# A change to a kernel

A Trainium2 kernel in Tile for eight cores. Each change is traced through the code before it is run; then its result is given, and at the end why.

## The inputs

From the reference program:

~~~python
D_MODEL = 1024
BATCH = 1
SEQ = 256
DEPTH = 4
HEAD_DIM = 64
N_HEADS = D_MODEL // HEAD_DIM
D_FF = 2816
NORM_EPS = 1e-6
N_MIXERS = 3
REL_BUCKETS = 32
REL_MAX_DIST = 1024
QBLK = 128
A_KV_HEADS = 2
A_WINDOW = 128
B_KV_GROUPS = 4
CMP_LEN = 32
CMP_STRIDE = 16
CMP_HIDDEN = 256
SLC_BLK = 64
SLC_TOPK = 16
B_WINDOW = 512
B_QCHUNK = 128
MOBA_BLK = 256
MOBA_TOPK = 3
MOBA_QCHUNK = 64
NEG = -1e30
TINY = 1e-30
A_IN = N_HEADS * HEAD_DIM + 2 * A_KV_HEADS * HEAD_DIM
B_IN = N_HEADS * HEAD_DIM + 6 * B_KV_GROUPS * HEAD_DIM + 3 * N_HEADS
C_IN = 3 * N_HEADS * HEAD_DIM
N_A_LAYERS = (DEPTH + 2) // 3
N_B_LAYERS = (DEPTH + 1) // 3
N_C_LAYERS = DEPTH // 3
kernel_name = "hybrid_swa_nsa_moba_macaron"
_drawn_inputs = setup_float32
def setup_float32(seed: int = 0) -> dict:
    key = jax.random.key(0)
    ks = jax.random.split(key, 16)
    f32 = jnp.float32
    hd = N_HEADS * HEAD_DIM
    def nrm(k, shape, fan_in):
        return jax.random.normal(k, shape, f32) * fan_in ** -0.5
    return {
        "x": jax.random.normal(ks[0], (BATCH, SEQ, D_MODEL), f32),
        "rel_bias": 0.5 * jax.random.normal(ks[1], (REL_BUCKETS, N_HEADS), f32),
        "norm_g": 1.0 + 0.05 * jax.random.normal(ks[2], (DEPTH, 6, D_MODEL), f32),
        "ffn_w_in": nrm(ks[3], (DEPTH, 2, D_MODEL, 2 * D_FF), D_MODEL),
        "ffn_w_out": nrm(ks[4], (DEPTH, 2, D_FF, D_MODEL), D_FF),
        "a_w_in": nrm(ks[5], (N_A_LAYERS, D_MODEL, A_IN), D_MODEL),
        "a_w_out": nrm(ks[6], (N_A_LAYERS, hd, D_MODEL), hd),
        "a_sinks": jax.random.normal(ks[7], (N_A_LAYERS, N_HEADS), f32),
        "b_w_in": nrm(ks[8], (N_B_LAYERS, D_MODEL, B_IN), D_MODEL),
        "b_w_out": nrm(ks[9], (N_B_LAYERS, hd, D_MODEL), hd),
        "b_cmp_pos": 0.5 * jax.random.normal(ks[10], (N_B_LAYERS, 2, CMP_LEN, HEAD_DIM), f32),
        "b_cmp_w1": nrm(ks[11], (N_B_LAYERS, 2, CMP_LEN * HEAD_DIM, CMP_HIDDEN), CMP_LEN * HEAD_DIM),
        "b_cmp_w2": nrm(ks[12], (N_B_LAYERS, 2, CMP_HIDDEN, HEAD_DIM), CMP_HIDDEN),
        "c_w_in": nrm(ks[13], (N_C_LAYERS, D_MODEL, C_IN), D_MODEL),
        "c_w_out": nrm(ks[14], (N_C_LAYERS, hd, D_MODEL), hd),
    }
def setup_float32(seed=0):
    import zlib
    import numpy as np
    out = dict(_drawn_inputs(seed))
    spreads = {}
    factors = {}
    for name, (base, spread) in spreads.items():
        noise = np.random.default_rng([zlib.crc32(name.encode()), seed]).standard_normal(out[name].shape)
        drawn = base * np.exp(spread * noise) if base else spread * noise
        out[name] = __import__('jax').numpy.asarray(drawn.astype(out[name].dtype))
    for name, factor in factors.items():
        out[name] = (out[name] * factor).astype(out[name].dtype)
    return out
def setup_inputs():
    return {k: jnp.asarray(v).astype(jnp.bfloat16) for k, v in setup_float32(0).items()}
~~~

## The kernel

This version passes the check below.

~~~python
import numpy as np
import ml_dtypes
import concourse.bass as bass
import concourse.tile as tile
from concourse import mybir
BF = mybir.dt.bfloat16
F32 = mybir.dt.float32
I32 = mybir.dt.int32
ACT = mybir.ActivationFunctionType
ALU = mybir.AluOpType
AX = mybir.AxisListType
GROUPS = [list(range(8))]
NEG = -1e30
EPS = 1e-6
D = 1024
FF = 2816
FC = FF // 8
DEPTH = 4
MAGIC = 1597163007.0
RC0, RC1, RC2 = 1.91755947, -1.33602820, 0.418452658
BUCKET_STARTS = [(i, i) for i in range(17)] + [
    (21, 17), (27, 18), (35, 19), (46, 20), (59, 21), (77, 22), (99, 23),
    (128, 24), (166, 25), (216, 26),
]
def input_shard_spec():
    return {}
def _bucket_of(dist):
    b = 0
    for start, bucket in BUCKET_STARTS:
        if dist >= start:
            b = bucket
    return b
def _constants():
    ident = np.eye(128, dtype=np.float32)
    flip = np.eye(128, dtype=np.float32)[::-1].copy()
    onehot = np.zeros((128, 768), dtype=np.float32)
    for variant, window in ((0, 128), (1, 512)):
        for n in range(383):
            dist = n - 127
            col = variant * 384 + n
            if dist < 0 or dist >= window:
                onehot[32, col] = NEG
            else:
                onehot[_bucket_of(dist), col] = 1.0
    cmp_mask = np.zeros((128, 32), dtype=np.float32)
    for half in range(2):
        for q in range(128):
            for n in range(15):
                if n * 16 + 31 > half * 128 + q:
                    cmp_mask[q, half * 16 + n] = NEG
    eps = np.zeros((128, 128), dtype=np.float32)
    eps[0] = float(np.float32(EPS).astype(ml_dtypes.bfloat16))
    eps[1] = EPS - eps[0]
    ones = np.ones((128, 16), dtype=np.float32)
    return np.concatenate([ident, flip, onehot, cmp_mask, eps, ones], axis=1)
def interleave(*streams):
    live = []
    for n, g in enumerate(streams):
        if g is not None:
            t = next(g, None)
            if t is not None:
                live.append([t, n, g])
    while live:
        first = min(live, key=lambda e: (e[0], e[1]))
        t = next(first[2], None)
        if t is None:
            live.remove(first)
        else:
            first[0] = max(t, first[0])
class _Kernel:
    def __init__(self, tc, ins, out):
        self.tc, self.nc, self.ins, self.out = tc, tc.nc, ins, out
        self.loaded = {}
        self.queue = []
    def sync_dep(self, later, earlier):
        self.tc.add_manual_dep(
            later.ins,
            earlier.ins.name,
            mybir.DependencyInfo(mybir.DependencyClass.Sync, mybir.DependencyReason.DATA),
            reason="paced load",
        )
    def plan_weights(self):
        ins, pid, W = self.ins, self.pid, self.wpool
        def ffn(i, w):
            t_in = W.tile([128, 8, 2, FC], BF, name="w_in", tag="w_in", bufs=3)
            t_out = W.tile([128, 3, D], BF, name="w_out", tag="w_out", bufs=3)
            src = ins["ffn_w_in"][i, w].rearrange("(k p) (u f) -> p k u f", p=128, u=2)
            srco = ins["ffn_w_out"][i, w]
            jobs = []
            for k in range(8):
                jobs.append((t_in[:, k], src[:, k, :, bass.ds(pid * FC, FC)], 128 * 2 * FC * 2))
            for t in range(3):
                m = min(128, FC - t * 128)
                jobs.append((t_out[0:m, t, :], srco[bass.ds(pid * FC + t * 128, m), :], m * D * 2))
            return (t_in, t_out), jobs
        def wo(name, j):
            t = W.tile([128, D], BF, name="w_mix_out", tag="w_mix_out", bufs=2)
            return t, [(t[:], ins[name][j, bass.ds(pid * 128, 128), :], 128 * D * 2)]
        def cols(t, c0, src, start, n):
            return (t[:, :, c0:c0 + n], src[:, :, bass.ds(start, n)], 1024 * n * 2)
        def mix_a(j):
            t = W.tile([128, 8, 320], BF, name="w_mix", tag="w_mix", bufs=2)
            src = ins["a_w_in"][j].rearrange("(k p) f -> p k f", p=128)
            g = self.nc.s_assert_within(pid >> 2, 0, 1) * 64
            jobs = [
                cols(t, 0, src, pid * 128, 128),
                cols(t, 128, src, g + 1024, 64),
                cols(t, 192, src, g + 1024, 64),
                cols(t, 256, src, g + 1152, 64),
            ]
            o, more = wo("a_w_out", j)
            return (t, o), jobs + more
        def mix_b():
            t = W.tile([128, 8, 776], BF, name="w_mix", tag="w_mix", bufs=2)
            src = ins["b_w_in"][0].rearrange("(k p) f -> p k f", p=128)
            g = self.nc.s_assert_within(pid >> 1, 0, 3) * 64
            jobs = [cols(t, 0, src, pid * 128, 128)]
            c = 128
            for idx in (0, 0, 1, 1, 2, 2, 4, 4, 3, 5):
                jobs.append(cols(t, c, src, g + 1024 + idx * 256, 64))
                c += 64
            jobs.append(cols(t, c, src, pid * 6 + 2560, 6))
            w1 = W.tile([128, 2, 16, 256], BF, name="w_cmp1", tag="w_cmp1", bufs=1)
            w2 = W.tile([128, 2, 2, 2, 64], BF, name="w_cmp2", tag="w_cmp2", bufs=1)
            for kv in range(2):
                s1 = ins["b_cmp_w1"][0, kv].rearrange("(i p) c -> p i c", p=128)
                for q in range(2):
                    jobs.append((w1[:, kv, q * 8:q * 8 + 8, :], s1[:, q * 8:q * 8 + 8, :], 1024 * 512))
                s2 = ins["b_cmp_w2"][0, kv].rearrange("(h p) c -> p h c", p=128)
                for dup in range(2):
                    jobs.append((w2[:, kv, :, dup, :], s2, 256 * 128))
            o, more = wo("b_w_out", 0)
            return (t, w1, w2, o), jobs + more
        def mix_c():
            t = W.tile([128, 8, 384], BF, name="w_mix", tag="w_mix", bufs=2)
            src = ins["c_w_in"][0].rearrange("(k p) f -> p k f", p=128)
            jobs = [cols(t, u * 128, src, pid * 128 + u * 1024, 128) for u in range(3)]
            o, more = wo("c_w_out", 0)
            return (t, o), jobs + more
        order = []
        for i in range(DEPTH):
            kind, j = i % 3, i // 3
            order.append((("ffn", i, 0), lambda i=i: ffn(i, 0)))
            order.append((("mix", i), [lambda j=j: mix_a(j), mix_b, mix_c][kind]))
            order.append((("ffn", i, 1), lambda i=i: ffn(i, 1)))
        self.order = order
        self.next_group = 0
    def next_job(self):
        while not self.queue:
            if self.next_group >= len(self.order):
                return None
            key, make = self.order[self.next_group]
            self.next_group += 1
            tiles, jobs = make()
            self.loaded[key] = tiles
            self.queue = [(key, job) for job in jobs]
        return self.queue.pop(0)
    def pump(self, nbytes, after=None, stop_after=None):
        while nbytes > 0:
            job = self.next_job()
            if job is None:
                return
            key, (dst, src, size) = job
            d = self.nc.sync.dma_start(out=dst, in_=src)
            if after is not None:
                self.sync_dep(d, after)
            nbytes -= size
    def weights(self, key):
        while key not in self.loaded or any(k == key for k, _ in self.queue):
            self.pump(1)
        return self.loaded[key]
    def sem(self):
        s = self.cc.sems[self.sem_i]
        self.sem_i += 1
        return s
    def all_to_all(self, half, src):
        r = self.recv[half]
        sem = self.sem()
        inc = self.cc.remote_dma_broadcast_einops(
            r[:], src, remote_sem=sem, rearrange="R p S f -> S p R f")
        self.cc.wait_inc(sem, inc, acquire=[r[:]])
        return r
    def all_gather(self, half, src):
        g = self.hbuf[half]
        sem = self.sem()
        inc = self.cc.remote_dma_broadcast_einops(
            g[:], src, remote_sem=sem, repeat="R p f -> S p R f")
        self.cc.wait_inc(sem, inc, acquire=[g[:]])
        return g
    def hk(self, half, k):
        return self.hbuf[half][:].rearrange("p r (k t) -> p r k t", k=8)[:, :, k, :]
    def gain(self, tbl, i, j):
        c = (i * 6 + j) * 8
        return tbl[:, c:c + 8].unsqueeze(2).broadcast_to([128, 8, 16])
    def rsqrt_ops(self, v, times, eng=None):
        S = self.small
        eng = eng or self.nc.vector
        yield times[0]
        y = S.tile([128, 16], F32, name="y0")
        eng.tensor_scalar(y[:].bitcast(I32), v.bitcast(I32), -0.5, MAGIC, ALU.mult, ALU.add)
        self.yq = (y, None)
        yield times[1]
        a = S.tile([128, 16], F32, name="na")
        eng.tensor_tensor(a[:], y[:], y[:], ALU.mult)
        yield times[2]
        w = S.tile([128, 16], F32, name="nw")
        eng.tensor_tensor(w[:], a[:], v, ALU.mult)
        yield times[3]
        p = S.tile([128, 16], F32, name="np")
        eng.tensor_scalar(p[:], w[:], RC2, RC1, ALU.mult, ALU.add)
        yield times[4]
        q = S.tile([128, 16], F32, name="nq")
        eng.tensor_tensor(q[:], p[:], w[:], ALU.mult)
        self.yq = (y, q)
    def mean_square(self, sq, eps, scale):
        nc = self.nc
        ms = self.psum.tile([128, 512], F32, name="ps_ms", tag="pm", bufs=1)
        v = ms[:, 0:16]
        nc.tensor.matmul(v, eps, scale, start=True, stop=False)
        for k in range(8):
            nc.tensor.matmul(v, self.mean1[:], sq[:, k, :], start=False, stop=(k == 7))
        return v
    def raw_gather(self, half, i, j):
        nc, S = self.nc, self.small
        x = self.x[half]
        hg = S.tile([128, 8, 16], BF, name="hg")
        nc.vector.tensor_tensor(hg[:], x[:], self.gain(self.gains, i, j), ALU.mult)
        sq = S.tile([128, 8, 16], BF, name="sq")
        nc.scalar.activation(sq[:], x[:], ACT.Square)
        self.all_gather(half, hg[:].rearrange("p k t -> p (k t)"))
        return sq
    def scale_ops(self, half, sq, t_ms, times):
        nc, S = self.nc, self.small
        yield t_ms
        ms = self.mean_square(sq, self.eps_rows, self.one_cols)
        yield times[0] - 0.01
        v = S.tile([128, 16], F32, name="vsb")
        nc.scalar.activation(v[:], ms, ACT.Copy)
        self.v2[half] = v
        yield from self.rsqrt_ops(v[:], times, nc.gpsimd)
        y, q = self.yq
        yield times[5]
        r0 = S.tile([128, 16], F32, name="r0")
        nc.gpsimd.tensor_scalar(r0[:], q[:], RC0, None, ALU.add)
        yield times[6]
        r = S.tile([128, 16], F32, name="rown")
        nc.gpsimd.tensor_tensor(r[:], r0[:], y[:], ALU.mult)
        self.scale_gather(half, r)
    def scale_gather(self, half, r):
        dst = self.rall[half]
        sem = self.sem()
        inc = self.cc.remote_dma_broadcast_einops(dst[:], r[:], remote_sem=sem, repeat="R p f -> S p R f")
        self.cc.wait_inc(sem, inc, acquire=[dst[:]])
    def rb(self, half, m):
        return self.rall[half][0:m].rearrange("p r t -> p (r t)")
    def tail(self, half, i, j, ffn, nxt):
        nc, S = self.nc, self.small
        yield 1.34
        r = self.recv[half]
        ps = self.psum.tile([128, 8, 16], F32, name="ps_y", tag="py", bufs=1)
        for s in range(8):
            nc.tensor.matmul(ps[:].rearrange("p k t -> p (k t)"), self.ident[:], r[:, s, :],
                             start=(s == 0), stop=(s == 7))
        yield 1.95
        sq = S.tile([128, 8, 16], BF, name="sqy")
        nc.scalar.activation(sq[:], ps[:], ACT.Square)
        yg = S.tile([128, 8, 16], F32, name="yg")
        nc.vector.tensor_tensor(yg[:], ps[:], self.gain(self.gains_h if ffn else self.gains, i, j), ALU.mult)
        yield 2.25
        if ffn:
            v = self.mean_square(sq, self.eps4[:], self.v2[half][:])
        else:
            v = self.mean_square(sq, self.eps_rows, self.one_cols)
        u = S.tile([128, 8, 16], F32, name="nu")
        for now in self.rsqrt_ops(v, (2.7, 2.9, 3.1, 3.35, 3.55)):
            if now == 3.1:
                yield 2.95
                nc.gpsimd.tensor_tensor(u[:], yg[:], self.yq[0][:].unsqueeze(1).broadcast_to([128, 8, 16]), ALU.mult)
            yield now
        yield 3.8
        t = S.tile([128, 8, 16], F32, name="yn")
        nc.vector.scalar_tensor_tensor(t[:], self.yq[1][:].unsqueeze(1).broadcast_to([128, 8, 16]), RC0, u[:],
                                       ALU.add, ALU.mult)
        yield 4.15
        xn = self.xpool.tile([128, 8, 16], F32, name="xn", tag=f"x{half}")
        nc.vector.tensor_tensor(xn[:], t[:], self.x[half][:], ALU.add)
        self.x[half] = xn
        yield 4.5
        if nxt is None:
            self.finish(half)
            return
        sq = self.raw_gather(half, *nxt)
        yield from self.scale_ops(half, sq, 4.75, (5.15, 5.3, 5.35, 5.4, 5.7, 6.0, 6.1))
    def send_partial(self, half, ysb):
        self.all_to_all(half, ysb[:].rearrange("p s k t -> p s (k t)"))
    def project(self, half, lhs, rhs, nk, t0, t1):
        nc = self.nc
        yield t0
        banks = [self.psum.tile([128, 4, 128], F32, name="ps_c", tag="pc", bufs=2) for _ in range(2)]
        for t in range(nk):
            if t == nk - 1:
                yield t1
            for k in range(8):
                nc.tensor.matmul(banks[k // 4][:, k % 4, :], lhs(t, k), rhs(t),
                                 start=(t == 0 and k % 4 == 0), stop=(t == nk - 1),
                                 skip_group_check=True)
        ysb = self.work.tile([128, 8, 8, 16], BF, name="ysb")
        out = ysb[:].rearrange("p s k t -> p k s t")
        src = [banks[b][:].rearrange("p k (s t) -> p k s t", s=8) for b in range(2)]
        yield t1 + 0.35
        nc.scalar.activation(out[:, 0:4], src[0], ACT.Copy)
        yield t1 + 0.55
        nc.vector.tensor_copy(out[:, 4:7], src[1][:, 0:3])
        yield t1 + 0.8
        last = nc.scalar.activation(out[:, 7:8], src[1][:, 3:4], ACT.Copy)
        yield t1 + 1.0
        self.send_partial(half, ysb)
        self.pump(self.slot_bytes, after=last)
    def ffn(self, half, i, w):
        nc = self.nc
        w_in, w_out = self.weights(("ffn", i, w))
        aT = self.work.tile([128, 3, 128], BF, name="aT")
        def rows(t):
            return min(128, FC - t * 128)
        events = []
        mm = ((0.0, 0.45), (0.9, 1.8), (2.5, 2.95))
        silu = ((1.2, 1.55, 1.45, 1.9), (1.6, 1.9, 2.4, 2.6), (3.15, 3.4, 3.6, 3.95))
        banks = {}
        g, th, p = {}, {}, {}
        def gemm(t, u):
            m = rows(t)
            ps = self.psum.tile([128, 128], F32, name="ps_a", tag="pa", bufs=4)
            banks[t, u] = ps
            for k in range(8):
                nc.tensor.matmul(ps[0:m, :], w_in[:, k, u, t * 128:t * 128 + m], self.hk(half, k),
                                 start=(k == 0), stop=(k == 7))
        def act(t, stage):
            m = rows(t)
            if stage == 0:
                g[t] = self.work.tile([128, 128], F32, name="g")
                nc.vector.tensor_tensor(g[t][0:m], banks[t, 0][0:m], self.rb(half, m), ALU.mult)
            elif stage == 1:
                th[t] = self.work.tile([128, 128], F32, name="th")
                nc.scalar.activation(th[t][0:m], g[t][0:m], ACT.Tanh, scale=0.5)
            elif stage == 2:
                p[t] = self.work.tile([128, 128], F32, name="p")
                nc.vector.tensor_tensor(p[t][0:m], g[t][0:m], banks[t, 1][0:m], ALU.mult)
            else:
                nc.vector.scalar_tensor_tensor(aT[0:m, t, :], th[t][0:m], 1.0, p[t][0:m], ALU.add, ALU.mult)
        for t in range(3):
            for u in range(2):
                events.append((mm[t][u], gemm, t, u))
            for stage in range(4):
                events.append((silu[t][stage], act, t, stage))
        out = self.project(
            half,
            lambda t, k: w_out[0:rows(t), t, k * 128:k * 128 + 128],
            lambda t: aT[0:rows(t), t, :],
            3, 3.4, 4.3)
        early = next(out)
        events.append((early, None, 0, 0))
        events.sort(key=lambda e: e[0])
        t_out = None
        for t, fn, x, y in events:
            if t_out is not None and t_out <= t:
                yield t_out
                t_out = next(out)
            yield t
            if fn is None:
                t_out = next(out)
            else:
                fn(x, y)
        yield t_out
        yield from out
    def scaled(self, out, ps, half, lo=0):
        n = out.shape[0]
        r = self.rall[half][lo:lo + n].rearrange("p r t -> p (r t)")
        self.nc.vector.tensor_tensor(out, ps, r, ALU.mult)
    def lin_T(self, half, w, c0):
        ps = self.psum.tile([128, 128], F32, name="ps_q", tag="pa", bufs=4)
        for k in range(8):
            self.nc.tensor.matmul(ps[:], w[:, k, c0:c0 + 128], self.hk(half, k), start=(k == 0), stop=(k == 7))
        return ps
    def lin_N(self, half, w, c0, n):
        ps = self.psum.tile([128, 128], F32, name="ps_n", tag="pa", bufs=4)
        for k in range(8):
            self.nc.tensor.matmul(ps[0:n, :], w[:, k, c0:c0 + n], self.hk(half, k), start=(k == 0), stop=(k == 7))
        return ps
    def v_evac(self, half, ps, n):
        vT = self.work.tile([128, 128], BF, name="vT")
        self.scaled(vT[0:n, :], ps[0:n, :], half)
        return vT
    def flipped(self, vT, n):
        pt = self.psum.tile([128, 128], BF, name="ps_nt", tag="pa", bufs=4)
        self.nc.tensor.transpose(pt[:, 0:n], vT[0:n, :], self.ident[0:n, 0:n])
        return pt[:, 0:n]
    def scores(self, half, hd, qT, kT, bias):
        nc = self.nc
        nk = half + 1
        lo = hd * 64
        ps = self.psum.tile([128, nk * 128], F32, name="ps_s", tag="pc", bufs=2)
        nc.tensor.matmul(ps[:], qT[lo:lo + 64, :], kT[lo:lo + 64, 0:nk * 128], start=True, stop=False,
                         skip_group_check=True)
        for kt in range(nk):
            off = (half - kt) * 128
            nc.tensor.matmul(ps[:, kt * 128:kt * 128 + 128], bias[:, hd, off:off + 128], self.flip[:],
                             start=False, stop=True, skip_group_check=True)
        return ps
    def row_max(self, ps, sink=None, clamp=None):
        nc, S = self.nc, self.small
        nm = S.tile([128, 1], F32, name="nm", bufs=8)
        nc.vector.tensor_reduce(nm[:], ps, AX.X, ALU.max, negate=True)
        if sink is not None:
            nc.vector.tensor_tensor(nm[:], nm[:], sink[1], ALU.min)
        if clamp is not None:
            nc.vector.tensor_scalar(nm[:], nm[:], clamp, None, ALU.min)
        return nm
    def exps(self, ps, nm, n, sink=None):
        nc, S = self.nc, self.small
        es = None
        if sink is not None:
            es = S.tile([128, 1], F32, name="es", bufs=8)
            nc.scalar.activation(es[:], sink[0], ACT.Exp, bias=nm[:])
        p = self.work.tile([128, 256], BF, name="p_exp", bufs=6)
        den = S.tile([128, 1], F32, name="den", bufs=8)
        nc.scalar.activation(p[:, 0:n], ps, ACT.Exp, bias=nm[:], accum_out=den[:])
        return p, den, es
    def diag(self, scale):
        d = self.work.tile([128, 128], BF, name="diag", bufs=6)
        self.nc.vector.tensor_scalar(d[:], self.ident[:], scale, None, ALU.mult)
        return d
    def transposed(self, p, n, d):
        nc = self.nc
        nk = -(-n // 128)
        m = min(n, 128)
        ps = self.psum.tile([128, nk * 128], F32, name="ps_t", tag="pa", bufs=4)
        for kt in range(nk):
            nc.tensor.matmul(ps[0:m, kt * 128:kt * 128 + 128], p[:, kt * 128:kt * 128 + m], d[:], start=True, stop=True)
        return ps
    def evacuated(self, ps, n, engine):
        nk = -(-n // 128)
        m = min(n, 128)
        pT = self.work.tile([128, 256], BF, name="pT", bufs=6)
        if engine is self.nc.vector:
            engine.tensor_copy(pT[0:m, 0:nk * 128], ps[0:m, :])
        else:
            engine.activation(pT[0:m, 0:nk * 128], ps[0:m, :], ACT.Copy)
        return pT
    def inverse(self, den, es):
        nc, S = self.nc, self.small
        rd = S.tile([128, 1], F32, name="rd", bufs=8)
        if es is not None:
            nc.vector.tensor_scalar(rd[:], den[:], es[:], 1e-30, ALU.add, ALU.max)
        else:
            nc.vector.tensor_scalar(rd[:], den[:], 1e-30, None, ALU.max)
        nc.vector.reciprocal(rd[:], rd[:])
        return rd
    def plain_mixer(self, half, w, wo, nv, vcol, bias, sinks=None):
        nc = self.nc
        nk = half + 1
        n = nk * 128
        yield 0.0
        if half == 0:
            self.kT = self.kvp.tile([128, 256], BF, name="kT", tag="kT0")
            self.vN = self.kvp.tile([128, 2, 134], BF, name="vN", tag="vN")
        kT, vN = self.kT, self.vN
        psq = self.lin_T(half, w, 0)
        yield 0.45
        psk = self.lin_T(half, w, 128)
        yield 0.9
        psv = self.lin_N(half, w, 256, nv)
        yield 1.2
        qT = self.q_evac(half, psq)
        yield 1.4
        self.scaled(kT[:, half * 128:half * 128 + 128], psk[:], half)
        yield 1.6
        vT = self.v_evac(half, psv, nv)
        yield 1.8
        sc = [self.scores(half, hd, qT, kT, bias) for hd in range(2)]
        yield 2.1
        pvn = self.flipped(vT, nv)
        sink = [None if sinks is None else (sinks[0][:, hd:hd + 1], sinks[1][:, hd:hd + 1]) for hd in range(2)]
        nm = []
        for hd in range(2):
            yield 2.15 + 0.3 * hd
            nm.append(self.row_max(sc[hd][:], sink[hd]))
        yield 2.5
        nc.scalar.activation(vN[:, half, 0:nv], pvn, ACT.Copy)
        pd = []
        for hd in range(2):
            yield 2.7 + 0.3 * hd
            pd.append(self.exps(sc[hd][:], nm[hd], n, sink[hd]))
        dg = []
        for hd in range(2):
            yield 3.15 + 0.3 * hd
            rd = self.inverse(pd[hd][1], pd[hd][2])
            yield 3.45 + 0.3 * hd
            dg.append(self.diag(rd[:]))
        pT = []
        pts = []
        for hd in range(2):
            yield 3.6 + 0.3 * hd
            pts.append(self.transposed(pd[hd][0], n, dg[hd]))
        for hd in range(2):
            yield 4.0 + 0.3 * hd
            pT.append(self.evacuated(pts[hd], n, nc.scalar if hd == 0 else nc.vector))
        po = self.psum.tile([128, 128], F32, name="ps_o", tag="py", bufs=1)
        for hd in range(2):
            yield 4.3 + 0.3 * hd
            for kt in range(nk):
                nc.tensor.matmul(po[hd * 64:hd * 64 + 64, :], vN[:, kt, vcol(hd):vcol(hd) + 64],
                                 pT[hd][:, kt * 128:kt * 128 + 128], start=(kt == 0), stop=(kt == nk - 1))
        yield from self.attn_out(half, po, wo, 4.8)
    def attn_out(self, half, po, wo, t0):
        yield t0
        oT = self.work.tile([128, 128], BF, name="oT")
        self.nc.vector.tensor_copy(oT[:], po[:])
        yield from self.project(half, lambda t, k: wo[:, k * 128:k * 128 + 128], lambda t: oT[:], 1, t0 + 0.25, t0 + 0.3)
    def q_evac(self, half, ps):
        qT = self.work.tile([128, 128], BF, name="qT")
        self.nc.vector.scalar_tensor_tensor(qT[:], ps[:], 0.125, self.rb(half, 128), ALU.mult, ALU.mult)
        return qT
    def mixer_a(self, half, i):
        w, wo = self.weights(("mix", i))
        j = i // 3
        return self.plain_mixer(half, w, wo, 64, lambda hd: 0, self.bias_a, (self.sink[:, j], self.nsink[:, j]))
    def mixer_c(self, half, i):
        w, wo = self.weights(("mix", i))
        return self.plain_mixer(half, w, wo, 128, lambda hd: hd * 64, self.bias_b)
    def mixer_b(self, half, i):
        nc, S = self.nc, self.small
        w, w1, w2, wo = self.weights(("mix", i))
        nk = half + 1
        if half == 0:
            self.ks = self.kvp.tile([128, 256], BF, name="kTs", tag="kT0")
            self.kw = self.kvp.tile([128, 256], BF, name="kTw", tag="kT1")
            self.vN = self.kvp.tile([128, 2, 134], BF, name="vNb", tag="vN")
            self.c2 = [self.kvp.tile([128, 260], BF, name=f"c2_{kv}", tag=f"c2_{kv}") for kv in range(2)]
            self.hg = self.kvp.tile([128, 2, 2, 16], BF, name="hg", tag="hg")
            self.kcb = self.kvp.tile([128, 16], BF, name="kcb", tag="kcb")
            self.hbias = self.kvp.tile([128, 2, 2], F32, name="hbias", tag="hbias")
        ks, kw, vN, c2, hg, kcb = self.ks, self.kw, self.vN, self.c2, self.hg, self.kcb
        h0 = half * 128
        n = nk * 128
        nb, n0 = (7, 0) if half == 0 else (8, 7)
        nn = n0 + nb
        yield 0.0
        pkc = self.lin_T(half, w, 128)
        yield 0.45
        pvc = self.lin_T(half, w, 256)
        yield 0.6
        self.scaled(c2[0][0:64, h0 + 1:h0 + 129], pkc[0:64, :], half)
        self.scaled(c2[0][64:128, h0:h0 + 128], pkc[64:128, :], half, 64)
        yield 0.9
        psq = self.lin_T(half, w, 0)
        yield 1.1
        self.scaled(c2[1][0:64, h0 + 1:h0 + 129], pvc[0:64, :], half)
        self.scaled(c2[1][64:128, h0:h0 + 128], pvc[64:128, :], half, 64)
        yield 1.4
        psk = self.lin_T(half, w, 384)
        yield 1.52
        qT = self.q_evac(half, psq)
        yield 1.9
        if half == 0:
            stage = [self.work.tile([128, 16, 8], BF, name="cstage", bufs=2) for _ in range(2)]
            for kv in range(2):
                cv = c2[kv][:, 1:129].rearrange("p (m i l) -> p i m l", m=8, i=8)
                nc.gpsimd.tensor_copy(stage[kv][:, :, 7:8], self.posT[:, kv * 16:kv * 16 + 16].unsqueeze(2))
                nc.gpsimd.tensor_copy(stage[kv][:, 0:8, 0:7], cv[:, :, 0:7, 0])
                nc.gpsimd.tensor_copy(stage[kv][:, 8:16, 0:7], cv[:, :, 1:8, 0])
        def crhs(kv, q):
            if half == 0:
                return stage[kv][:, q, :]
            c = 16 * n0 + 2 * q + 1
            return c2[kv][:, c:c + 113:16]
        pkw = self.lin_T(half, w, 512)
        yield 2.3
        self.scaled(ks[:, h0:h0 + 128], psk[:], half)
        yield 2.75
        sc1 = [self.scores(half, hd, qT, ks, self.bias_b) for hd in range(2)]
        yield 3.0
        psv = self.lin_N(half, w, 640, 128)
        yield 3.1
        self.scaled(kw[:, h0:h0 + 128], pkw[:], half)
        yield 3.2
        nm1 = [self.row_max(sc1[hd][:]) for hd in range(2)]
        yield 3.35
        psg = self.lin_N(half, w, 768, 6)
        e1 = []
        for hd in range(2):
            yield 3.6 + 0.35 * hd
            e1.append(self.exps(sc1[hd][:], nm1[hd], n))
        yield 3.7
        vT = self.v_evac(half, psv, 128)
        yield 4.0
        gT = self.v_evac(half, psg, 6)
        yield 4.2
        hps = self.psum.tile([128, 2, 2, 8], F32, name="ps_h", tag="pa", bufs=4)
        def compress(kv):
            for hh in range(2):
                for q in range(16):
                    nc.tensor.matmul(hps[:, kv, hh, :], w1[:, kv, q, hh * 128:hh * 128 + 128], crhs(kv, q),
                                     start=(q == 0), stop=(q == 15))
        compress(0)
        yield 5.6
        sc2 = [self.scores(half, hd, qT, kw, self.bias_b) for hd in range(2)]
        yield 5.9
        pvn = self.flipped(vT, 128)
        pgn = self.flipped(gT, 6)
        yield 5.95
        nm2 = [self.row_max(sc2[hd][:]) for hd in range(2)]
        yield 6.0
        compress(1)
        yield 6.3
        gth = S.tile([128, 6], F32, name="gth")
        nc.scalar.activation(gth[:], pgn, ACT.Tanh, scale=0.5)
        yield 6.4
        nc.vector.tensor_copy(vN[:, half, 0:128], pvn)
        e2 = [self.exps(sc2[hd][:], nm2[hd], n) for hd in range(2)]
        def gate(hd, br, e):
            rd = S.tile([128, 1], F32, name="rd", bufs=8)
            nc.vector.tensor_scalar(rd[:], e[1][:], 1e-30, 2.0, ALU.max, ALU.mult)
            nc.vector.reciprocal(rd[:], rd[:])
            gc = S.tile([128, 1], F32, name="gc", bufs=8)
            nc.vector.scalar_tensor_tensor(gc[:], gth[:, hd * 3 + br:hd * 3 + br + 1], 1.0, rd[:], ALU.add, ALU.mult)
            return self.diag(gc[:])
        yield 6.7
        dg1 = [gate(hd, 1, e1[hd]) for hd in range(2)]
        yield 7.6
        if half == 0:
            nc.vector.tensor_copy(self.hbias[:], hps[:, :, :, 7])
        hx = S.tile([128, 2, 2, 8], F32, name="hx")
        hxv = hx[:].rearrange("p a b n -> p (a b) n")
        nc.vector.tensor_tensor(hxv, hps[:].rearrange("p a b n -> p (a b) n"),
                                self.hbias[:].rearrange("p a b -> p (a b)").unsqueeze(2).broadcast_to([128, 4, 8]), ALU.add)
        yield 7.65
        pts1 = [self.transposed(e1[hd][0], n, dg1[hd]) for hd in range(2)]
        yield 7.9
        h2 = S.tile([128, 32], F32, name="h2")
        hxf = hx[:].rearrange("p a b n -> p (a b n)")
        nc.vector.tensor_tensor(h2[:], hxf, hxf, ALU.mult)
        nc.vector.tensor_scalar(h2[:], h2[:], 0.044715, 1.0, ALU.mult, ALU.add)
        nc.vector.tensor_tensor(h2[:], h2[:], hxf, ALU.mult)
        yield 8.0
        dg2 = [gate(hd, 2, e2[hd]) for hd in range(2)]
        pT1 = [self.evacuated(pts1[hd], n, nc.scalar) for hd in range(2)]
        yield 8.3
        h3 = S.tile([128, 32], F32, name="h3")
        nc.scalar.activation(h3[:], h2[:], ACT.Tanh, scale=0.7978845608028654)
        yield 8.35
        pts2 = [self.transposed(e2[hd][0], n, dg2[hd]) for hd in range(2)]
        po = self.psum.tile([128, 128], F32, name="ps_o", tag="py", bufs=1)
        def local(hd, br, pT):
            for kt in range(nk):
                nc.tensor.matmul(po[hd * 64:hd * 64 + 64, :], vN[:, kt, (br - 1) * 64:br * 64],
                                 pT[:, kt * 128:kt * 128 + 128], start=(br == 1 and kt == 0), stop=False,
                                 skip_group_check=True)
        for hd in range(2):
            local(hd, 1, pT1[hd])
        yield 8.6
        nc.vector.scalar_tensor_tensor(
            hg[:].rearrange("p a b n -> p (a b) n")[:, :, n0:n0 + nb],
            h3[:].rearrange("p (a n) -> p a n", a=4)[:, :, 0:nb], 1.0, hxv[:, :, 0:nb], ALU.add, ALU.mult)
        yield 8.8
        pk = self.psum.tile([128, 16], F32, name="ps_kc", tag="pa", bufs=4)
        for hh in range(2):
            nc.tensor.matmul(pk[:, 0:nb], w2[:, 0, hh].rearrange("p a b -> p (a b)"), hg[:, 0, hh, n0:n0 + nb],
                             start=(hh == 0), stop=(hh == 1))
        yield 9.0
        nc.scalar.activation(kcb[:, n0:n0 + nb], pk[:, 0:nb], ACT.Copy, scale=0.5)
        pT2 = [self.evacuated(pts2[0], n, nc.vector)]
        pv = self.psum.tile([128, 64], F32, name="ps_vc", tag="pa", bufs=4)
        for hh in range(2):
            nc.tensor.matmul(pv[0:nn, :], hg[:, 1, hh, 0:nn], w2[:, 1, hh, 0, :], start=(hh == 0), stop=(hh == 1))
        pT2.append(self.evacuated(pts2[1], n, nc.vector))
        yield 9.2
        sc0 = []
        for hd in range(2):
            lo = hd * 64
            ps = self.psum.tile([128, 16], F32, name="ps_sc", tag="pc", bufs=2)
            nc.tensor.matmul(ps[:, 0:nn], qT[lo:lo + 64, :], kcb[lo:lo + 64, 0:nn], start=True, stop=False)
            nc.tensor.matmul(ps[:, 0:nn], self.ident[:], self.cmask[:, half * 16:half * 16 + nn], start=False, stop=True)
            sc0.append(ps)
        yield 9.4
        nm0 = [self.row_max(sc0[hd][:, 0:nn], clamp=1e29) for hd in range(2)]
        yield 9.5
        e0 = [self.exps(sc0[hd][:, 0:nn], nm0[hd], nn) for hd in range(2)]
        vcb = self.work.tile([128, 64], BF, name="vcb")
        nc.scalar.activation(vcb[0:nn, :], pv[0:nn, :], ACT.Copy, scale=0.5)
        for hd in range(2):
            local(hd, 2, pT2[hd])
        yield 10.0
        dg0 = [gate(hd, 0, e0[hd]) for hd in range(2)]
        yield 10.2
        pts0 = [self.transposed(e0[hd][0], nn, dg0[hd]) for hd in range(2)]
        pT0 = [self.evacuated(pts0[0], nn, nc.scalar), self.evacuated(pts0[1], nn, nc.vector)]
        yield 10.6
        for hd in range(2):
            nc.tensor.matmul(po[hd * 64:hd * 64 + 64, :], vcb[0:nn, :], pT0[hd][0:nn, 0:128], start=False, stop=True,
                             skip_group_check=True)
        yield from self.attn_out(half, po, wo, 10.8)
    def finish(self, half):
        nc = self.nc
        fin = self.work.tile([16, D], BF, name="fin", bufs=2)
        for b in range(2):
            ps = self.psum.tile([16, 4, 128], F32, name="ps_f", tag="py", bufs=1)
            for k in range(4):
                nc.tensor.transpose(ps[:, k, :], self.x[half][:, b * 4 + k, :], self.ident32[:])
            if b == 0:
                nc.vector.tensor_copy(fin[:, 0:512], ps[:].rearrange("p k t -> p (k t)"))
            else:
                nc.scalar.activation(fin[:, 512:1024], ps[:].rearrange("p k t -> p (k t)"), ACT.Copy)
        sem = self.sem()
        dst = self.fin[half]
        inc = self.cc.remote_dma_broadcast_einops(dst[:], fin[:], remote_sem=sem, repeat="R p f -> S (R p) f")
        self.cc.wait_inc(sem, inc, acquire=[dst[:]])
        nc.sync.dma_start(out=self.out[0, half * 128:half * 128 + 128, :], in_=dst[:])
    def setup(self):
        nc, C, ins = self.nc, self.const, self.ins
        pid = self.pid
        xin = C.tile([32, D], BF, name="xin")
        for h in range(2):
            nc.sync.dma_start(out=xin[h * 16:h * 16 + 16, :], in_=ins["x"][0, bass.ds(pid * 16 + h * 128, 16), :])
        consts = _constants()
        cdram = nc.inline_tensor(consts.astype(ml_dtypes.bfloat16), name="k_consts")
        cst = C.tile([128, consts.shape[1]], BF, name="cst")
        nc.scalar.dma_start(out=cst[:], in_=cdram[:, :])
        self.ident = cst[:, 0:128]
        self.flip = cst[:, 128:256]
        onehot = cst[:, 256:1024]
        self.cmask = cst[:, 1024:1056]
        graw = C.tile([128, 2, 128], BF, name="graw")
        grows = ins["norm_g"].rearrange("a b (k p) -> (a b k) p", p=128)
        nc.scalar.dma_start(out=graw[:, 0, :], in_=grows[0:128, :])
        nc.scalar.dma_start(out=graw[0:64, 1, :], in_=grows[128:192, :])
        praw = C.tile([32, 128], BF, name="praw")
        nc.scalar.dma_start(out=praw[:], in_=ins["b_cmp_pos"][0].rearrange("v (i l) d -> (v i) (l d)", l=2))
        self.mean1 = C.tile([128, 128], BF, name="mean1")
        nc.vector.memset(self.mean1[:], 1.0 / D)
        self.eps4 = C.tile([128, 128], F32, name="eps4")
        nc.vector.memset(self.eps4[:], 0.0)
        nc.vector.memset(self.eps4[0:1, :], 4.0 * EPS)
        self.eps_rows = cst[:, 1056:1184]
        self.one_cols = cst[:, 1184:1200]
        tab = C.tile([33, 2], BF, name="tab")
        nc.vector.memset(tab[32:33, :], 1.0)
        nc.sync.dma_start(out=tab[0:32, :], in_=ins["rel_bias"][:, bass.ds(pid * 2, 2)])
        sraw = C.tile([128, 2, 2], BF, name="sraw")
        for j in range(2):
            s = ins["a_sinks"][j:j + 1, bass.ds(pid * 2, 2)]
            nc.sync.dma_start(out=sraw[:, j, :], in_=s.broadcast_to([128, 2]))
        self.pump(2200000 + 600000)
        self.ident32 = C.tile([128, 128], F32, name="ident32")
        nc.vector.tensor_copy(self.ident32[:], self.ident)
        psx = self.psum.tile([128, 8, 32], BF, name="ps_x", tag="pc", bufs=2)
        for k in range(8):
            nc.tensor.transpose(psx[:, k, :], xin[:, k * 128:k * 128 + 128], self.ident[0:32, 0:32])
        self.x = []
        for h in range(2):
            xt = self.xpool.tile([128, 8, 16], F32, name="xn", tag=f"x{h}")
            nc.vector.tensor_copy(xt[:], psx[:, :, h * 16:h * 16 + 16])
            self.x.append(xt)
        psg = self.psum.tile([128, 192], BF, name="ps_g", tag="pc", bufs=2)
        nc.tensor.transpose(psg[:, 0:128], graw[:, 0, :], self.ident)
        nc.tensor.transpose(psg[:, 128:192], graw[0:64, 1, :], self.ident[0:64, 0:64])
        self.gains = C.tile([128, 192], F32, name="gains")
        nc.vector.tensor_copy(self.gains[:], psg[:])
        pre = []
        for h in range(2):
            pre.append(self.raw_gather(h, 0, 0))
        for h in range(2):
            for _ in self.scale_ops(h, pre[h], 0, (0,) * 7):
                pass
        self.pump(600000)
        self.gains_h = C.tile([128, 192], F32, name="gains_h")
        nc.scalar.activation(self.gains_h[:], psg[:], ACT.Copy, scale=0.5)
        psp = self.psum.tile([128, 32], BF, name="ps_p", tag="pa", bufs=4)
        nc.tensor.transpose(psp[:], praw[:], self.ident[0:32, 0:32])
        self.posT = C.tile([128, 32], BF, name="posT")
        nc.vector.tensor_copy(self.posT[:], psp[:])
        self.sink = C.tile([128, 2, 2], F32, name="sink")
        nc.vector.tensor_copy(self.sink[:], sraw[:])
        self.nsink = C.tile([128, 2, 2], F32, name="nsink")
        nc.vector.tensor_scalar(self.nsink[:], sraw[:], -1.0, None, ALU.mult)
        etile = C.tile([2, 768], BF, name="etile")
        for v in range(2):
            pse = self.psum.tile([2, 384], F32, name="ps_e", tag="pa", bufs=4)
            nc.tensor.matmul(pse[:], tab[:], onehot[0:33, v * 384:v * 384 + 384], start=True, stop=True)
            nc.vector.tensor_copy(etile[:, v * 384:v * 384 + 384], pse[:])
        ed = self.dpool.tile([2, 768], BF, name="ed")
        nc.scalar.dma_start(out=ed[:], in_=etile[:])
        biases = []
        for v in range(2):
            b = C.tile([128, 2, 256], BF, name=f"bias{v}")
            base = ed[:, v * 384:v * 384 + 384]
            src = bass.AP(base.tensor, base.offset, [[1, 128], [768, 2], [1, 256]])
            nc.scalar.dma_start(out=b[:], in_=src)
            biases.append(b)
        self.bias_a, self.bias_b = biases
    def run(self):
        tc, nc = self.tc, self.nc
        with (
            tc.sbuf_pool(name="const", bufs=1) as self.const,
            tc.sbuf_pool(name="weights", bufs=1) as self.wpool,
            tc.sbuf_pool(name="work", bufs=3) as self.work,
            tc.sbuf_pool(name="small", bufs=4) as self.small,
            tc.sbuf_pool(name="xs", bufs=2) as self.xpool,
            tc.sbuf_pool(name="kv", bufs=2) as self.kvp,
            tc.psum_pool(name="psum", bufs=1) as self.psum,
            tc.tile_pool(name="dram", bufs=1, space=bass.MemoryType.DRAM) as self.dpool,
        ):
            self.recv = [self.const.tile([128, 8, 128], BF, name=f"recv{h}") for h in range(2)]
            self.hbuf = [self.const.tile([128, 8, 128], BF, name=f"hbuf{h}") for h in range(2)]
            self.rall = [self.const.tile([128, 8, 16], F32, name=f"rall{h}") for h in range(2)]
            self.v2 = [None, None]
            self.fin = [self.const.tile([128, D], BF, name=f"fin{h}") for h in range(2)]
            self.pid = nc.sync.partition_id()
            self.plan_weights()
            steps = []
            for i in range(DEPTH):
                steps.append(("ffn", i, 0, (i, 2)))
                steps.append(("mix", i, None, (i, 4)))
                steps.append(("ffn", i, 1, (i + 1, 0) if i + 1 < DEPTH else None))
            shared = [t[:] for t in self.recv + self.hbuf + self.rall + self.fin]
            self.sem_i = 0
            with tc.collective(replica_groups=GROUPS, shared_outs=shared, sems=74) as self.cc:
                self.setup()
                with tc.manual_schedule():
                    tail = None
                    for kind, i, w, nxt in steps:
                        for half in range(2):
                            self.slot_bytes = 1080000
                            if kind == "ffn":
                                main = self.ffn(half, i, w)
                                after = (half, i, 1 if w == 0 else 5, True, nxt)
                            else:
                                main = (self.mixer_a, self.mixer_b, self.mixer_c)[i % 3](half, i)
                                after = (half, i, 3, False, nxt)
                            interleave(main, tail)
                            tail = self.tail(*after)
                    interleave(tail, None)
def kernel(tc, ins, outs):
    _Kernel(tc, ins, outs[0]).run()
~~~

## The check

Each version is built for the chip and then run in the instruction-level simulator with its race detector on. The run must end, and the outputs must be finite and agree with the reference within bounds. A version can fail by a data race, a semaphore race, a deadlock, NaN or inf, wrong values, a read of memory that it has not written, or a refusal by the build. The simulator fills memory that was never written with NaN and refuses most reads of bytes that still belong to an earlier tile. Tile gives a tile its slot at its first write; tiles of one tag take their slots in the order in which the code first writes them, while other ready work may be reordered; a deadlock over slots is found when the kernel is built. The race detector takes semaphore waits and drains, with what follows from them, as order. Queue order serves between TensorE's matmuls and transposes, except in the row-tile case below; on another engine it does not order a compute instruction's write after an earlier compute instruction's read, whatever the distance. It also counts as data races, when nothing orders them, two engines on one PSUM bank and 32-partition quadrant, reads included; two matmuls from different row tiles of one tiling mode into one bank and quadrant; and two Pool instructions in which different Q7 cores both read or both write the same 16 partitions, the cores being counted from each operand's start partition. A wait on an engine's compute instruction covers its earlier compute instructions. Most reads of SBUF or PSUM bytes last written under another tensor's name are refused, padding included.

## Change 1, to the kernel above

~~~diff
--- before.py
+++ after.py
@@ -192,9 +192,9 @@
     def gain(self, tbl, i, j):
         c = (i * 6 + j) * 8
         return tbl[:, c:c + 8].unsqueeze(2).broadcast_to([128, 8, 16])
-    def rsqrt_ops(self, v, times, eng=None):
+    def rsqrt_ops(self, v, times):
         S = self.small
-        eng = eng or self.nc.vector
+        eng = self.nc.vector
         yield times[0]
         y = S.tile([128, 16], F32, name="y0")
         eng.tensor_scalar(y[:].bitcast(I32), v.bitcast(I32), -0.5, MAGIC, ALU.mult, ALU.add)
@@ -237,15 +237,13 @@
         v = S.tile([128, 16], F32, name="vsb")
         nc.scalar.activation(v[:], ms, ACT.Copy)
         self.v2[half] = v
-        yield from self.rsqrt_ops(v[:], times, nc.gpsimd)
+        yield from self.rsqrt_ops(ms, times)
         y, q = self.yq
         yield times[5]
-        r0 = S.tile([128, 16], F32, name="r0")
-        nc.gpsimd.tensor_scalar(r0[:], q[:], RC0, None, ALU.add)
-        yield times[6]
         r = S.tile([128, 16], F32, name="rown")
-        nc.gpsimd.tensor_tensor(r[:], r0[:], y[:], ALU.mult)
+        last = nc.vector.scalar_tensor_tensor(r[:], q[:], RC0, y[:], ALU.add, ALU.mult)
         self.scale_gather(half, r)
+        self.pump(self.slot_bytes, after=last)
     def scale_gather(self, half, r):
         dst = self.rall[half]
         sem = self.sem()
@@ -290,7 +288,7 @@
             self.finish(half)
             return
         sq = self.raw_gather(half, *nxt)
-        yield from self.scale_ops(half, sq, 4.75, (5.15, 5.3, 5.35, 5.4, 5.7, 6.0, 6.1))
+        yield from self.scale_ops(half, sq, 4.75, (5.1, 5.3, 5.5, 5.7, 5.9, 6.1))
     def send_partial(self, half, ysb):
         self.all_to_all(half, ysb[:].rearrange("p s k t -> p s (k t)"))
     def project(self, half, lhs, rhs, nk, t0, t1):
@@ -312,10 +310,9 @@
         yield t1 + 0.55
         nc.vector.tensor_copy(out[:, 4:7], src[1][:, 0:3])
         yield t1 + 0.8
-        last = nc.scalar.activation(out[:, 7:8], src[1][:, 3:4], ACT.Copy)
+        nc.scalar.activation(out[:, 7:8], src[1][:, 3:4], ACT.Copy)
         yield t1 + 1.0
         self.send_partial(half, ysb)
-        self.pump(self.slot_bytes, after=last)
     def ffn(self, half, i, w):
         nc = self.nc
         w_in, w_out = self.weights(("ffn", i, w))
@@ -324,7 +321,7 @@
             return min(128, FC - t * 128)
         events = []
         mm = ((0.0, 0.45), (0.9, 1.8), (2.5, 2.95))
-        silu = ((1.2, 1.55, 1.45, 1.9), (1.6, 1.9, 2.4, 2.6), (3.15, 3.4, 3.6, 3.95))
+        silu = ((1.3, 1.6, 1.5, 2.0), (1.7, 2.2, 2.4, 3.1), (3.15, 3.4, 3.6, 3.95))
         banks = {}
         g, th, p = {}, {}, {}
         def gemm(t, u):
@@ -346,7 +343,8 @@
                 p[t] = self.work.tile([128, 128], F32, name="p")
                 nc.vector.tensor_tensor(p[t][0:m], g[t][0:m], banks[t, 1][0:m], ALU.mult)
             else:
-                nc.vector.scalar_tensor_tensor(aT[0:m, t, :], th[t][0:m], 1.0, p[t][0:m], ALU.add, ALU.mult)
+                eng = nc.vector if t == 2 else nc.gpsimd
+                eng.scalar_tensor_tensor(aT[0:m, t, :], th[t][0:m], 1.0, p[t][0:m], ALU.add, ALU.mult)
         for t in range(3):
             for u in range(2):
                 events.append((mm[t][u], gemm, t, u))
@@ -742,6 +740,8 @@
         nc.vector.memset(self.eps4[0:1, :], 4.0 * EPS)
         self.eps_rows = cst[:, 1056:1184]
         self.one_cols = cst[:, 1184:1200]
+        self.slot_bytes = 0
+        self.pump(8 * 180224)
         tab = C.tile([33, 2], BF, name="tab")
         nc.vector.memset(tab[32:33, :], 1.0)
         nc.sync.dma_start(out=tab[0:32, :], in_=ins["rel_bias"][:, bass.ds(pid * 2, 2)])
@@ -749,7 +749,7 @@
         for j in range(2):
             s = ins["a_sinks"][j:j + 1, bass.ds(pid * 2, 2)]
             nc.sync.dma_start(out=sraw[:, j, :], in_=s.broadcast_to([128, 2]))
-        self.pump(2200000 + 600000)
+        self.pump(3 * 262144 + 400000)
         self.ident32 = C.tile([128, 128], F32, name="ident32")
         nc.vector.tensor_copy(self.ident32[:], self.ident)
         psx = self.psum.tile([128, 8, 32], BF, name="ps_x", tag="pc", bufs=2)
@@ -769,9 +769,8 @@
         for h in range(2):
             pre.append(self.raw_gather(h, 0, 0))
         for h in range(2):
-            for _ in self.scale_ops(h, pre[h], 0, (0,) * 7):
+            for _ in self.scale_ops(h, pre[h], 0, (0,) * 6):
                 pass
-        self.pump(600000)
         self.gains_h = C.tile([128, 192], F32, name="gains_h")
         nc.scalar.activation(self.gains_h[:], psg[:], ACT.Copy, scale=0.5)
         psp = self.psum.tile([128, 32], BF, name="ps_p", tag="pa", bufs=4)
~~~

### Trace

1. The diff, in order.
 - `rsqrt_ops` loses its `eng` argument and always runs on VectorE.
 - `scale_ops` passes the PSUM slice `ms` (tag `pm`, bufs=1) to it. It drops tile `r0`, and one VectorE `scalar_tensor_tensor` now writes `rown`. `self.pump(self.slot_bytes, after=last)` follows `scale_gather`.
 - `tail` passes six times instead of seven.
 - `project` loses its pump.
 - The `silu` times move. `aT` for t=0 and t=1 is written by GpSimd.
 - `setup` sets `slot_bytes = 0`, splits its weight pump in two, and drops the last `pump(600000)`.

2. Arguments and times. `rsqrt_ops` reads times[0..4] and `scale_ops` reads times[5], so six entries suffice in both `tail` and `setup` (`(0,) * 6`). The other caller in `tail` already passed no engine. `self.slot_bytes = 0` precedes the first `scale_ops`, so its pump meets `while nbytes > 0` with 0 and issues nothing.

3. Is `ms` legal for VectorE? `eng.tensor_scalar(y[:].bitcast(I32), v.bitcast(I32), ...)` takes one PSUM input. `tensor_tensor(w, a, v)` takes `a` from SBUF and `v` from PSUM. The Trainium skill allows a VectorE instruction at most one PSUM tensor input, and each has one. `tail` already feeds a PSUM `v` through these two lines.

4. Does the ScalarE copy of `ms` into `vsb` collide with VectorE's reads of the same bank? Both are accesses to one tile, `ps_ms`, and Tile serializes any same-bank pair of two engines within a tensor, reads included. `ps_y` is read the same way, by `Square` and by the `yg` multiply. No unordered pair remains.

5. `pm` has one slot, now held until the `nw` multiply. The next `ps_ms` is first written by the following tail at 2.25, or in `setup` by the second half. Each tail is drained by `interleave` before the next starts, and inside a tail the `mean_square` at 2.25 has its readers emitted by 3.1, before 4.75. The last reader always precedes the next first write, so no slot cycle arises.

6. `vsb` still holds the value for `self.v2[half]`, read by `mean_square(sq, self.eps4[:], self.v2[half][:])` after an FFN. GpSimd's reads of it are gone. Before a mixer it is written and never read, which leaves only its writer for the release. With four slots and two halves, at most one newer `vsb` precedes the read.

7. `rown`: r = (q + RC0)·y, the same value as the two removed operations. q and y are both SBUF fp32 tiles starting at partition 0. The broadcast reads `r[:]` after a VectorE write, just as it reads `hg`, which VectorE also writes. Semaphore use per gather is unchanged, so the total against `sems=74` is unchanged.

8. Setup pump. 8·180224 loads the eight `w_in` jobs of F00. The second call asks for 1186432: `w_out` takes 262144+262144+196608 = 720896, then A0 jobs of 262144, 131072 and 131072 bring it to 1245184. A0 is left with 393216 bytes. These are fresh slots.

9. Could a paced load now be emitted before its slot's old readers, giving a deadlock? Number the half-slots 0..23; the pump of tail n-1 falls in slot n.
 - Slot 0: no tail, no pump.
 - Slot 1: the A0 rest (393216) plus four F01 jobs.
 - Slot 2: F01 up to the last 196608. A0 is complete before its reads.
 - Slot 3: the F01 rest plus five F10 jobs.
 - Slot 4: F10 complete.
 - Slot 5: seven jobs of B, in the second `w_mix` slot, unused so far.
 - Slot 6: B through the two kv=0 `w1` pieces.
 - Slot 7: kv=0 `w2` and both kv=1 `w1` pieces.
 - Slot 8 (B, half 0): 327680 bytes of B are missing, namely kv=1 `w2` and `b_w_out`.

10. Is that gap a read of unwritten memory? `mixer_b` begins with `self.weights(("mix", i))`, which loops `self.pump(1)` while the queue holds that key. The three jobs are thus emitted before any B matmul, with no `after`; they queue behind loads whose `last` came earlier. It costs time only.

11. Later slots. F11 (slots 8–9) reuses F00, last read in slot 1. F20 (10–11) reuses F01, last read in slot 5. C (12) reuses A0, last read in slot 3. F21 (12–14) reuses F10, last read in slot 7. F30 (14–16) reuses F11, last read in slot 11. A3 (16–17) reuses B, last read in slot 9. F31 (17–19) reuses F20, last read in slot 13. Every old reader is emitted before the new write, and each group is complete before its step or is forced by `weights`.

12. Pacing edge. `last` is a VectorE instruction already emitted when the sync DMA is created. Nothing it needs waits on that DMA, so the edge points forward.

13. New `silu` order. t=0: g 1.3, p 1.5, tanh 1.6, aT 2.0. t=1: g 1.7 (bank from the 0.9 gemm), tanh 2.2, p 2.4 (bank from 1.8), aT 3.1. Project's first matmuls are emitted at 3.4 and read aT columns 0 and 1, both written. t=2 ends at 3.95, before 4.3. With `pa` bufs=4, the gemm at 2.5 takes the bank freed by g[0] at 1.3, and the one at 2.95 takes that of p[0] at 1.5. All old readers come first.

14. GpSimd `scalar_tensor_tensor`: `th` and `p` are SBUF fp32 and `aT` is SBUF bf16, so PSUM is not touched. For t=0 and 1, m is 128 and each operand starts at partition 0, so core k keeps to its own 16 partitions in every instruction. The two writes cover disjoint columns of `aT`, and TensorE's reads are tracked by Tile. Whether the builder takes this opcode on GpSimd is not printed; the Trainium skill lists no ban. That is a residual risk.

15. Do remote writes into `rall` or `hbuf` lose an ordering? A peer's next gather needs this core's partial, which depends on `ysb`, on every aT, and so on every g and p that consumed `rall` and the `hbuf` gemms. The change of engine keeps that data chain. GpSimd's order follows emission, identically on all cores, so no wait precedes its own cause.

16. Weighing: no fault is met on any schedule traced. The riskiest new accesses are the GpSimd write of `aT` and VectorE's reads of `ps_ms` beside ScalarE's copy. The first is closed by all-SBUF operands at partition 0, the second by Tile's same-bank ordering. The late weight load is closed by `while key not in self.loaded or any(...)`. The forecast is a pass, with the opcode's acceptance on GpSimd as the main doubt.

Verdict before the run: it passes the check (chance of passing: 83 in 100).

### Result

The version was refused by the build.

~~~text
ValueError: I-330: Engine Pool is invalid for TensorScalarPtr instruction. Must be DVE. A scalar_tensor_tensor runs only on the Vector engine (DVE), and the compiler refuses the program. Use nc.vector.scalar_tensor_tensor
~~~

## Trying a fix

The message says that a scalar_tensor_tensor (TensorScalarPtr) was placed on Pool and runs only on DVE. The change sets `eng = nc.vector if t == 2 else nc.gpsimd` in `act`, so stage 3 of t=0 and t=1 issues `eng.scalar_tensor_tensor` on Pool. Step 14 left the acceptance of this opcode as a doubt. Every other `scalar_tensor_tensor` is called on `nc.vector`, the new `rown` one included, so no other line has the slip. The repair has to compute (th + 1)·p with forms that Pool takes. The kernel that passed already ran `tensor_scalar` with an add and `tensor_tensor` with a multiply on `nc.gpsimd`, for `r0` and `rown`. Splitting the product into these two keeps both blocks on GpSimd, which moving the line back to VectorE would not.

~~~diff
--- before.py
+++ after.py
@@ -344,6 +344,9 @@
                 nc.vector.tensor_tensor(p[t][0:m], g[t][0:m], banks[t, 1][0:m], ALU.mult)
             else:
-                eng = nc.vector if t == 2 else nc.gpsimd
-                eng.scalar_tensor_tensor(aT[0:m, t, :], th[t][0:m], 1.0, p[t][0:m], ALU.add, ALU.mult)
+                if t == 2:
+                    nc.vector.scalar_tensor_tensor(aT[0:m, t, :], th[t][0:m], 1.0, p[t][0:m], ALU.add, ALU.mult)
+                else:
+                    nc.gpsimd.tensor_scalar(th[t][0:m], th[t][0:m], 1.0, None, ALU.add)
+                    nc.gpsimd.tensor_tensor(aT[0:m, t, :], th[t][0:m], p[t][0:m], ALU.mult)
         for t in range(3):
             for u in range(2):
~~~

Both Pool forms were built in the passing kernel. `th` is updated in place, so no tile or byte is added, and it has no other reader. The fp32 sum is rounded to bf16 only after the multiply. All operands start at partition 0 in SBUF, and Tile orders the add before the multiply. The remaining risk is a second fault in the untested pacing, or in the VectorE reads of `ps_ms`; the trace found neither, so a pass is likely. Chance of passing: 87 in 100.

The patched version passed the check.

The run confirms that GpSimd accepts the pair `tensor_scalar` and `tensor_tensor`, the in-place update of `th` included; the patched version was not run on a chip. The patch cures the fault for the check. Both `aT` blocks stay on GpSimd, so no part of the change is given up except the single fused instruction: each block now takes two.

## Why change 1 failed

The rule that decides the case is the build's own: the engine must accept the operation itself, and a `scalar_tensor_tensor` is accepted only on the Vector engine. Shapes, memories and order play no part. Before the change the call in stage 3 of `act` stood on `nc.vector` for every t, and that choice of engine protected it.

On a chip. The build refuses this version, so no program exists and nothing reaches a chip.

The trace in hindsight. Step 14 went wrong. It checked memory, dtype and partitions, then wrote "the Trainium skill lists no ban" and left the opcode as "a residual risk". Step 16 repeated the doubt, yet called the GpSimd write of `aT` "closed by all-SBUF operands at partition 0", which the opcode left open. The pass at 83 thus took a ban that was not found for an opcode that is accepted.

The printed code gave a warning. Before the change the elementwise work on GpSimd is only `tensor_scalar`, `tensor_tensor` and `tensor_copy`, while every `scalar_tensor_tensor` is on VectorE. The old `scale_ops` even split its add and multiply into two Pool instructions, and the same diff fuses them only on moving to `nc.vector`. That is evidence, not proof; the patched version uses the same split.

Step 9 also miscounts slot 5: 262144 + 6·131072 = 1048576 is below 1080000, so eight jobs of B go out, not seven. Its later slots still come out as stated.

To carry over. When a change moves an instruction to GpSimd, check that this engine accepts that exact operation, not only its memories and partitions; `scalar_tensor_tensor` is refused there, while the `tensor_tensor` multiply used here builds.
